# Transformer block: rotary projections, two attention branches, gated mix, convolutional feed-forward

A Trainium2 kernel in Tile, and a series of changes to it. Each change is traced through the code, then its result is given.

The kernel computes projections with seven block products in place of eight, each operand split by ACT and DVE into a high and a low F32R part and multiplied by three matmuls. In the pair loop, `seven_q` traces pair n's products on the PE while `put_w` splits pair n+1's weights into six `wpool` slots and one `xw0` slot, and `rotate_q` and `store_q` finish pair n-1 and write `qk_d`. Tile's dependencies order readers and writers; `in_turn` adds edges only on ACT and DVE, placing each block's instructions behind the last ones of the block before. Later, `load_a` and `load_b` read `qk_d` for the two attention branches. Their outputs are gated and mixed, and a feed-forward stage with convolution follows.

## The inputs

The reference program's inputs, by name, type and shape:

~~~text
x: float32 [1, 1024, 1024]
positions: int32 [1, 1024]
pre_mix_g: float32 [1, 1024]
w_in: float32 [1, 1024, 8192]
diff_lambda: float32 [1, 4, 64]
diff_head_g: float32 [1, 128]
w_a_out: float32 [1, 512, 1024]
w_b_out: float32 [1, 512, 1024]
w_mix_out: float32 [1, 1024, 1024]
post_mix_g: float32 [1, 1024]
pre_ffn_g: float32 [1, 1024]
w_up: float32 [1, 1024, 5632]
conv_w: float32 [1, 3, 5632]
conv_b: float32 [1, 5632]
w_down: float32 [1, 2816, 1024]
post_ffn_g: float32 [1, 1024]
~~~

## The kernel

This version passes the check below. Parts that the changes do not touch are left out, as marked.

~~~python
import functools
import itertools
import math
from contextlib import ExitStack, contextmanager, nullcontext
import numpy as np
import concourse.bacc as bacc
import concourse.bass as bass
import concourse.tile as tile
from concourse import mybir
from concourse._compat import with_exitstack
from concourse.bass_utils import run_bass_kernel_spmd
from concourse.masks import make_identity
F32 = mybir.dt.float32
F32R = mybir.dt.float32r
I32 = mybir.dt.int32
AF = mybir.ActivationFunctionType
ALU = mybir.AluOpType
AX = mybir.AxisListType
PSUM = bass.MemoryType.PSUM
DRAM = bass.MemoryType.DRAM
P = 128
S = 1024
D = 1024
KC = D // P
AH, QK = 4, 64
BG, BH = 3, 4
DIL = (1, 4, 8)
FF = 2816
NF = FF // P
EPS = 1e-6
THETA = 10000.0
LAM_INIT = 0.8 - 0.6 * math.exp(0.0)
MAGIC = 12582912.0
# ... lines 34 to 36 left out
NEG = -1.0e30
FULL = 3
NH = NF // 2
AHEAD, T1_AT, LAST = 4, 5, 7
MIX_UNITS = {3: (0,), 4: (1,), 5: (2, 4), 6: (5,), 7: (6, 3, 7)}
START_GATES, B_GATES = 8, (4, 5, 4, 5, 5, 5, 4, 5, 5, 5, 4, 5)
A_FILLS = ("gpggg", "gpgvgg", "wgpggg", "xgPgVgg")
SLOTS = 18
LEFT_PAD = 48
XT_BUFS, NORM_AT, ANGLES_AT, SINES_AT, TABLES_AT, STORE_AT = 6, 14, 25, 33, 34, {35: 0, 36: 3, 39: 2, 41: 1}
K_FIRST = (4, 0, 5, 1, 6, 2, 7, 3)
RSQRT_MAGIC = float(0x5F3759DF)
QA, KA, VA, QB, KB, VB, GT = 0, 512, 1024, 1536, 3072, 4608, 6144
def plan():
    order = []
    for h in range(AH):
        order += [QA + h * P, KA + h * P]
    for h in range(BH):
        for g in range(BG):
            order += [QB + g * 512 + h * P, KB + g * 512 + h * P]
    order += [GT + i * P for i in range(2 * KC)]
    return order
class Joined:
    def __init__(self, tiles):
        self.tiles = tiles
    def __getitem__(self, at):
        rows, cols = at
        n = cols.start // 512
        return self.tiles[n][rows, cols.start - n * 512 : cols.stop - n * 512]
@with_exitstack
def trunk(ctx: ExitStack, tc: tile.TileContext, a, out):
    nc = tc.nc
    dma = nc.sync.dma_start
    def open_pool(stack, name, bufs=1, side="left", **kw):
        if "space" not in kw:
            kw.update(side=side, reuse_waits="tile")
        return stack.enter_context(tc.tile_pool(name=name, bufs=bufs, **kw))
    edge = open_pool(ctx, "edge", side="right").tile([P, 24], F32, name="edge")
# ... lines 75 to 81 left out
    def psum(dt=F32, pool=acc, tag="acc"):
        return pool.tile([P, 512], dt, tag=tag, name=tag)
    raws_in = []
    def slot_w(pool=None, bufs=6):
        return [(pool or wpool).tile([P, 512], F32R, tag=t, name=n, bufs=bufs) for t, n in (("wh", "whi"), ("wl", "wlo"))]
    def load_raw(src, tag="raw", width=512, parts=1):
        raw = (raws_in[-1].tile([P, 512], F32, tag=tag, name="raw") if isinstance(tag, str) else tag)[:, :width]
        if src is None:
            return raw
        if parts > 1:
            for c in range(0, width, width // parts):
                dma(raw[:, c : c + width // parts], src[:, c : c + width // parts])
            return raw
        to = raw if src.dtype == F32 else raw.bitcast(I32)
        dma(to if len(src.shape) == 2 else to.rearrange("p (b c) -> p b c", c=src.shape[-1]), src)
        return raw
    def load_unit(src, pool=None, tag="w", bufs=3, scale=None):
        if pool:
            hi, lo = (pool.tile([P, 1024], F32R, tag=t, name=n, bufs=bufs) for t, n in zip(tag, ("whi", "wlo")))
# ... lines 101 to 109 left out
        return hi, lo
    def sub(eng, lo, src, hi):
        eng.tensor_tensor(lo, src, hi.bitcast(F32), op=ALU.subtract)
    def split(hi, lo, src, eng=None):
        copy = nc.scalar.activation(hi, src, AF.Copy)
        sub(eng or nc.vector, lo, src, hi)
        return copy.ins
    def mm3(o, sh, sl, mh, ml, first, last, on=False):
        nc.tensor.matmul(o, sh, mh, start=first, stop=False, skip_group_check=on)
        nc.tensor.matmul(o, sl, mh, start=False, stop=False, skip_group_check=on)
        return nc.tensor.matmul(o, sh, ml, start=False, stop=last, skip_group_check=on).ins
    def rsqrt(ss, n, pool, tag, eps=EPS):
        width = ss.shape[-1]
        v, y, w = (pool.tile([P, width], F32, tag=tag + c, name=tag + c) for c in "vyw")
# ... lines 124 to 140 left out
    def rsqrt_row(x, y):
        v, r, w = (tiny.tile([P, 1], F32, tag="r1" + c, name="r1" + c) for c in "vyw")
# ... lines 143 to 151 left out
    def unscaled(g):
        nc.vector.tensor_scalar(g, g, -0.5 / D, None, op0=ALU.mult)
    def halves():
        return [slice(i * 512, (i + 1) * 512) for i in range(2)]
    ident = const.tile([P, P], F32, name="ident")
    make_identity(nc, ident)
    ones = const.tile([P, LEFT_PAD], F32, name="ones")
# ... lines 159 to 161 left out
    ghead = const.tile([P, 1], F32, name="ghead")
    tab_d = dram.tile([3, P, S], F32, name="tab_d")
    oa_d = dram.tile([AH, P, S], F32, name="oa_d")
    ob_d = dram.tile([BH, P, S], F32, name="ob_d")
    og_d = dram.tile([BH, BG, P, S], F32, name="og_d")
    st_d = dram.tile([BH, BG, 2, S], F32, name="st_d")
    e_d = dram.tile([BH, BG, S], F32, name="e_d")
    v_d = dram.tile([S, 2048], F32, name="v_d")
    gt_d = dram.tile([2 * KC, P, S], F32, name="gt_d")
    x2_d = dram.tile([S, D], F32, name="x2_d")
    c_d = dram.tile([NF, P, S], F32, name="c_d")
    qk_d = dram.tile([2 * (AH + BG * BH), 2, P, S], F32, name="qk_d")
# ... lines 174 to 177 left out
    xh = xg.tile([P, KC, S], F32R, name="xh")
    xl = xg.tile([P, KC, S], F32R, name="xl")
# ... lines 180 to 190 left out
    def put_gate(i, sl, ps):
        t = rt.tile([P, 512], F32, tag="t2", name="gate")
        nc.vector.tensor_tensor(t, ps, rstd_row[:, sl], op=ALU.mult)
        nc.scalar.dma_start(gt_d[i][:, sl], t)
    def gate(i):
        return proj_t(GT + i * P, lambda half, sl, ps: put_gate(i, sl, ps))
# ... lines 197 to 199 left out
    def behind_marks():
        with ExitStack() as stack:
            for ins in marks.values():
                stack.enter_context(tc.issue_after(ins))
            yield
    tail = {}
    @contextmanager
    def in_turn():
        with ExitStack() as stack:
            for ins in tail.values():
                stack.enter_context(tc.issue_after(ins))
            last = nc.cur_bb.bb.instructions[-1]
            yield
            traced = nc.cur_bb.bb.instructions
            start = next(k for k in reversed(range(len(traced))) if traced[k] is last) + 1
            for ins in traced[start:]:
                if ins.engine in (nc.scalar.engine, nc.vector.engine):
                    tail[str(ins.engine)] = ins
    def later(n, fn, ahead=30):
        due.append((clock[0] + n, fn, ahead))
        due.sort(key=lambda d: d[0])
    def do_due():
        _, fn, ahead = due.pop(0)
        with tc.high_priority(offset=ahead) if ahead else nullcontext():
            fn()
    def jobs(todo, weight=lambda i: 1):
        for i, fn in enumerate(todo):
            with tc.high_priority(offset=30):
# ... lines 228 to 234 left out
    def rest_due(weight):
        n = len(due)
        while due:
            do_due()
            yield weight / n
# ... lines 240 to 257 left out
    rstd_row = open_pool(attn, "row", side="right").tile([P, S], F32, name="rstd_row")
# ... lines 259 to 262 left out
    t4, t2, t3 = ([xw0.tile([P, 4, 512], F32R, tag=n + p, name=n + p) for p in "hl"] for n in ("t4", "t2", "t3"))
    st_tb = ExitStack()
    tb = open_pool(st_tb, "tb", side="right")
    def wide(tag, name, shape=(P, S)):
        return (tabs if tag in ("sin", "cos") else tb).tile(list(shape), F32, tag=tag, name=name)
    kq, tq = [slice(i * 4, (i + 1) * 4) for i in range(2)], halves()
    b11, b12, b21, b22 = ([t[:, k, t_] for t in (xh, xl)] for k in kq for t_ in tq)
    def f32(v):
        return v.bitcast(F32)
    def tt(o, x, y, op=ALU.subtract):
        nc.vector.tensor_tensor(o, x, y, op=op)
    def slot(name, shape=(P, S), dt=F32R):
        return slots.tile(list(shape), dt, tag="slot", name=name, bufs=SLOTS)
    def angles(pos, sin_of, cos_of, tmp):
        ang = tmp.tile([P, S], F32, tag="ang", name="ang")
        kk = tmp.tile([P, S], F32, tag="kk", name="kk")
# ... lines 279 to 281 left out
        for dst, off in ((sin_of, 0.0), (cos_of, 0.25)):
# ... lines 283 to 285 left out
            nc.vector.scalar_tensor_tensor(dst, kk, -C2, dst, op0=ALU.mult, op1=ALU.add)
            nc.vector.scalar_tensor_tensor(dst, kk, -C3, dst, op0=ALU.mult, op1=ALU.add)
            shift = off * 2 * math.pi
            nc.vector.tensor_scalar(dst, dst, 3.1415925 - shift, -3.1415925 - shift, op0=ALU.min, op1=ALU.max)
    nlam = const.tile([P, 1], F32, name="nlam")
    t1_raw = [tb.tile([P, 2, 512], F32, tag=t, name="t1") for t in ("kk", "ang")]
    def plus(out, x, g, y, op):
        nc.vector.scalar_tensor_tensor(out, x, g, y, op0=ALU.mult, op1=op)
    def split_x(k, sl, src):
        g = gpre[:, k : k + 1]
        nc.scalar.activation(xh[:, k, sl], src, AF.Copy, scale=g)
        plus(xl[:, k, sl], src, g, f32(xh[:, k, sl]), ALU.subtract)
    def sums_x(k, low, high):
        g1, g2 = gpre[:, k : k + 1], gpre[:, k + 4 : k + 5]
        e, o = (wide(t, t, (P, 2, 512)) for t in ("sin", "cos"))
        nt1 = t1_raw[k // 2][:, k % 2]
        nc.scalar.activation(e[:, 0], low[:, 512:], AF.Copy, scale=g1)
        plus(nt1, low[:, :512], g1, e[:, 0], ALU.subtract)
        nc.scalar.activation(b12[0][:, k], nt1, AF.Copy, scale=-1.0)
        plus(b12[1][:, k], nt1, -1.0, f32(b12[0][:, k]), ALU.subtract)
        plus(o[:, 0], high[:, 512:], g2, nt1, ALU.add)
        split(t2[0][:, k], t2[1][:, k], o[:, 0])
        plus(e[:, 1], high[:, 512:], g2, e[:, 0], ALU.subtract)
        split(t3[0][:, k], t3[1][:, k], e[:, 1])
        plus(o[:, 1], high[:, :512], g2, o[:, 0], ALU.subtract)
        split(t4[0][:, k], t4[1][:, k], o[:, 1])
        split_x(k + 4, halves()[1], high[:, 512:])
    ssx = tb.tile([P, 8], F32, name="ssx")
    rows_x = []
    def norm_x(m):
# ... lines 316 to 319 left out
        if m < 8:
            rows_x.append(wide(("kk", "ang", "sin", "cos")[m % 4], "rows"))
            nc.gpsimd.dma_start(rows_x[m], a["x"][m * P : (m + 1) * P])
        if m == 10:
            nc.vector.tensor_copy(rstd, rsqrt(ssx, D, tb, "rx"))
    def make_sines(*tab):
        nc.scalar.activation(tab[0], tab[0], AF.Sin)
        nc.scalar.activation(tab[1], tab[1], AF.Sin, bias=half_pi)
    def turn_norms():
        spread = rstd_row.rearrange("p (m q) -> p m q", q=P)
        nc.vector.tensor_copy(spread, rstd.unsqueeze(2).to_broadcast([P, 8, P]))
        for half, sl in enumerate(halves()):
            row = psum(F32, ps_s, "s")
            for b in range(4):
                nc.tensor.transpose(row[:, b * P : (b + 1) * P], spread[:, half * 4 + b], ident)
            nc.scalar.activation(rstd_row[:, sl], row, AF.Copy)
    def scale_tables(*tab):
        neg = tb.tile([P, S], F32, tag="kk", name="neg")
        for sl in halves():
            plus(neg[:, sl], tab[0][:, sl], -1.0, rstd_row[:, sl], ALU.mult)
            tt(tab[0][:, sl], tab[0][:, sl], rstd_row[:, sl], ALU.mult)
            tt(tab[1][:, sl], tab[1][:, sl], rstd_row[:, sl], ALU.mult)
        for t, to in zip((tab[1], tab[0], neg), tab_d):
            nc.gpsimd.dma_start(to, t)
    def lambda_scale():
# ... lines 345 to 348 left out
        ls, le = (tiny.tile([P, 2], F32, tag="mx", name="ls") for _ in range(2))
# ... lines 350 to 353 left out
    with ExitStack() as st_y:
# ... lines 355 to 359 left out
        def turns(pattern, *ps):
            ks = [iter(range(4)) for _ in ps]
            return [(ps[c], 1, next(ks[c])) for c in pattern]
        steps_v += [("p1", 1, k) for k in range(4)] + turns((0, 0, 1, 0, 1, 0, 1, 1), "p5", "p6")
        steps_v += turns((0, 0, 1, 1, 1, 1, 0, 0), "p3", "p7") + [("p4", 1, k) for k in range(4)]
        wz = [t[:, k % 2] for t in [wv.tile([P, 2, 512], F32, tag=f"wz{i}", name="wz") for i in range(2)] for k in range(2)]
        ready, got_v = {}, {}
        tags = rt_tags = itertools.cycle(("raw", "t1", "t2"))
        def more_tags():
            for tag in itertools.cycle(("ang", "kk", "sin", "cos")):
                t = wide(tag, "raw")
                for sl in halves():
                    yield t[:, sl]
                    yield next(rt_tags)
        def new_y(name, pool=None):
            return [(pool or yv).tile([P, 512], F32, tag=f"y{name}{m}", name="yv") for m in range(4)]
        def fetch_v(n):
            p, i, k = steps_v[n]
            which = {"p1": ((0, 0),), "p2": ((0, 1),), "p5": ((1, 0), (1, 1)), "p6": ((0, 0),), "p7": ((0, 0), (1, 0)),
                     "p4": ((1, 1),), "p3": ((0, 1),)}[p]
            got_v[n] = [load_raw(a["w_v"][j * 4 + k][:, (2 * i + c) * 512 : (2 * i + c + 1) * 512], next(tags), parts=1 if n else 2)
                        for c, j in which]
        def ready_v(n, w=512):
            p, _, k = steps_v[n]
            raw = got_v.pop(n)
            src = wz[k] if p in ("p5", "p6", "p3") else raw[0]
            if p == "p5":
# ... lines 387 to 391 left out
            if p == "p3":
                tt(src, raw[0], src)
            ready[n] = slot_w()
            for c in range(0, 512, w):
                marks["ACT"] = split(*(t[:, c : c + w] for t in ready[n]), src[:, c : c + w])
        def take_v(p, i, m, ps):
            r0, r1 = (rstd[:, j * 4 + m : j * 4 + m + 1] for j in range(2))
            def copy(to, r):
                if i:
                    nc.scalar.activation(to, ps, AF.Copy, scale=r)
                else:
                    nc.scalar.activation(to, ps, AF.Copy)
            def add(to, r):
                if i:
                    plus(to, ps, r, to, ALU.add)
                else:
                    tt(to, ps, to, ALU.add)
            if p == "p2":
                nc.scalar.activation(quarter[0, i][m], ps, AF.Copy)
            if p == "p1":
                tt(quarter[0, i][m], ps, quarter[0, i][m], ALU.add)
# ... lines 413 to 422 left out
        def put_v(q, i, scale):
            c, j = q // 2, q % 2
            for m in range(4):
                y, tk = quarter[q, i][m], j * 4 + m
                if scale:
                    nc.vector.tensor_scalar(y, y, rstd[:, tk : tk + 1], None, op0=ALU.mult)
                nc.gpsimd.dma_start(v_d[tk * P : (tk + 1) * P, (2 * i + c) * 512 : (2 * i + c + 1) * 512], y)
        quarter = {(0, i): new_y(f"a{i}") for i in range(2)}
        banks = {}
        def step_v(n):
# ... lines 433 to 438 left out
            use = banks[p in ("p1", "p6", "p7", "p4")]
            wh, wl = ready.pop(n)
            for m in range(4):
                tk = slice(m * P, (m + 1) * P)
# ... lines 443 to 451 left out
        with ExitStack() as st0:
            prep = open_pool(st0, "prep")
            xts = {}
            def load_x(j, half, parts=(512,)):
                if half == 0:
                    xts[j] = prep.tile([P, S], F32, tag="xt", name="xt", bufs=XT_BUFS)
# ... lines 458 to 464 left out
            for _ in range(5):
                nc.tensor.matmul(idle[:, :256], zeros[:, :P], zeros[:, :256], start=True, stop=True)
            nc.scalar.activation(rstd[:, 0:1], ones[:, 0:1], AF.Copy)
            for j in range(KC):
                fetch_v(j)
                parts = (512,) if j else (128, 384)
# ... lines 471 to 496 left out
            for n in range(10, 12):
                ready_v(n)
        yw = open_pool(st_y, "yw")
        made, fetched = 12, 14
        places_y = {("p6", 1): (1, "a0", yv), ("p5", 1): (3, "b3", yw), ("p4", 1): (2, "b2", yw)}
        quarter.update({(q, 0): new_y(f"b{q}", yw) for q in range(1, 4)})
        pairs = [order.index(QA + h * P) // 2 for h in range(AH)]
        pairs += [order.index(QB + g * 512 + h * P) // 2 for p in range(2) for g in range(BG) for h in (2 * p, 2 * p + 1)]
        sums_q, ws_q = {}, {}
        slots_q = itertools.repeat(slot_w)
        wide_s = []
        def sum_tile():
            if not wide_s:
                wide_s.extend(t[:, k] for t in [wv.tile([P, 2, 512], F32, tag=f"wz{i}", name="s") for i in range(2)] for k in range(2))
            return wide_s.pop(0)
        def quarters(n):
            return [w_in[2 * pairs[n] + c][:, sl] for c in range(2) for sl in halves()]
        def begin(src, scale=None):
            t = sum_tile()
            if scale:
                nc.scalar.activation(t, src, AF.Copy, scale=scale)
            else:
                dma(t, src)
            return t
        def add_to(t, src):
            nc.gpsimd.dma_start(t, src, accum_op=ALU.add)
        def sums_a(n):
            d11, d12, d21, d22 = quarters(n)
            to = sums_q[n] = {"a11": load_raw(d11, "raw"), "s1": begin(d21), "a22": load_raw(d22, "t1"), "a12": load_raw(d12, "t2")}
            to["s3"] = begin(to["s1"], -1.0)
            to["s2"] = begin(to["a11"], -1.0)
            add_to(to["s1"], d22)
            add_to(to["s3"], d11)
            add_to(to["s2"], to["s1"])
        def sums_b(n):
            _, d12, _, _ = quarters(n)
            to = sums_q[n]
            to["s4"] = begin(to["s2"], -1.0)
            add_to(to["s4"], d12)
        def put_w(n, *names):
            for name in names if n < len(pairs) else ():
                t = ws_q.setdefault(n, {})[name] = next(slots_q)()
                split(*t, sums_q[n][name])
        for n in range(8, len(steps_v)):
            p, i, k = steps_v[n]
# ... lines 542 to 555 left out
            if n == ANGLES_AT:
                pos = [load_raw(a["positions"][sl].partition_broadcast(P), next(tags)) for sl in halves()]
                args = [wide(n_, n_) for n_ in ("sin", "cos")]
                angles(pos, *args, tb)
            if n in STORE_AT:
                put_v(STORE_AT[n], 0, True)
# ... lines 562 to 571 left out
            if n == len(steps_v) - 3:
                with in_turn():
                    put_w(0, "a11")
            if n == len(steps_v) - 1:
                with in_turn():
                    sums_b(0)
                    put_w(0, "a22", "a12")
            with in_turn() if n >= len(steps_v) - 4 else nullcontext():
                step_v(n)
            if n == len(steps_v) - 1:
                with in_turn():
                    put_w(0, "s2", "s3", "s1")
                    slots_q = iter([lambda: slot_w(xw0, 1)])
                    put_w(0, "s4")
            if k == 3 and i and p in ("p1", "p7", "p4", "p3"):
                put_v({"p1": 0, "p7": 3, "p4": 2, "p3": 1}[p], 1, p == "p1")
    st_tb.close()
    with ExitStack() as st_q:
        pq = open_pool(st_q, "pq")
        sum_tile = lambda: pq.tile([P, 512], F32, tag="s", name="s", bufs=8)
        ops_q = dict(p1=("a11", b11), p6=("s2", t2), p2=("a12", b21), p7=("s3", t3), p5=("s1", b12), p4=("a22", t4), p3=("s4", b22))
        slots_q = itertools.cycle([slot_w] * 6 + [lambda: slot_w(xw0, 1)])
        banks_q = itertools.cycle([lambda q=q, t=t: psum(F32, q, t) for q, t in
                                   ((pt, "pt"), (pt, "pt"), (ps_s, "s"), (ps_s, "s"), (acc, "acc"), (acc, "acc"), (acc, "acc"), (ps_o, "o"))])
        def rotate_q(n, c, u):
            sw = pq.tile([P, S], F32, tag="sw", name="sw", bufs=2)
            for src, dst in ((up_half, low_half), (low_half, up_half)):
                nc.scalar.activation(sw[dst], u[src], AF.Copy)
            nc.vector.tensor_tensor(u, u, tab[0], op=ALU.mult)
            nc.vector.tensor_tensor(sw, sw, tab[1], op=ALU.mult)
            nc.vector.tensor_tensor(u, u, sw, op=ALU.add)
        def store_q(n, c, u):
            head, dil = pairs[n], 1 if pairs[n] < AH else DIL[(pairs[n] - AH) % BG]
            hi, lo = (pq.tile([P, S], F32R, tag=t, name=t, bufs=2) for t in ("qkh", "qkl"))
            if dil == 1:
                split(hi, lo, u)
            else:
                split(*(t.rearrange("p (r i) -> p r i", r=dil) for t in (hi, lo)), u.rearrange("p (i r) -> p r i", r=dil))
            for i, t in enumerate((hi, lo)):
                if head >= AH:
                    dma(qk_d[2 * head + c, i], f32(t))
                for b in range(4 if head < AH else 0):
                    to = (b % 2 * 2 + b // 2) * 32
                    dma(qk_d[2 * head + c, i, to : to + 32], f32(t[b * 32 : (b + 1) * 32]))
        def quick(fn, *args, **kw):
            with tc.high_priority(offset=60):
                return fn(*args, **kw)
        def seven_q(n, ws):
            us = [pq.tile([P, S], F32, tag="u", name="u", bufs=4) for _ in range(2)]
            c11, c12, c21, c22 = (u[:, sl] for u in us for sl in halves())
            def made(p, bank=None):
                w, x = ops_q[p]
                first = bank is None
                bank = next(banks_q)() if first else bank
                for k in range(4):
                    c = slice(k * P, (k + 1) * P)
                    mm3(bank, ws[w][0][:, c], ws[w][1][:, c], x[0][:, k], x[1][:, k], first and k == 0, k == 3, not first)
                return bank
            add = functools.partial(quick, nc.vector.tensor_tensor, op=ALU.add)
            copy = functools.partial(quick, nc.scalar.activation, func=AF.Copy)
            m1 = made("p1")
            copy(c11, m1)
            yield
            m4 = made("p4")
            made("p2", m1)
            m6 = made("p6")
            add(c12, m6, c11)
            copy(c11, m1)
            yield
            m7 = made("p7")
            add(c22, m7, c12)
            add(c21, m4, c22)
            yield
            m5 = made("p5")
            add(c22, m5, c22)
            yield us
            made("p3", m5)
            add(c12, m5, c12)
            yield
        def load_tabs(first, n):
            cos, sin = (wide(t, t) for t in ("cos", "sin"))
            for q in range(0, P, n):
                to = slice(q, q + n)
                dma(cos[to], tab_d[0][first : first + n])
                dma(sin[to], tab_d[1 if q >= 64 else 2][first : first + n])
            return cos, sin
        tab = load_tabs(64, 32)
        up_half, low_half = slice(0, 64), slice(64, 128)
        before, old = None, None
        for n in range(len(pairs) + 1):
            fresh = n < len(pairs)
            made_q = seven_q(n, ws_q.pop(n)) if fresh else iter([None] * 5)
            if n == AH + 1:
                tab = load_tabs(0, 64)
            next(made_q)
            if n:
                next(before)
                with in_turn():
                    rotate_q(n - 1, 1, old[1])
            with in_turn():
                if n == 0:
                    sums_a(1)
                    sums_b(1)
                put_w(n + 1, "a11")
                for m, fn in ((n + 1, sums_b), (n + 2, sums_a)) if n else ((2, sums_a),):
                    if m < len(pairs):
                        fn(m)
            if n:
                with in_turn():
                    store_q(n - 1, 1, old[1])
            next(made_q)
            if n:
                with in_turn():
                    rotate_q(n - 1, 0, old[0])
            with in_turn():
                put_w(n + 1, "a22", "a12")
            next(made_q)
            if n:
                with in_turn():
                    store_q(n - 1, 0, old[0])
            with in_turn():
                put_w(n + 1, "s2", "s3")
            old = next(made_q)
            if n == len(pairs) - 1:
                again = [load_raw(a["xT"][k][:, 512:], t) for k, t in enumerate(("raw", "t1", "t2", "raw"))]
                with in_turn():
                    for k in range(4):
                        split_x(k, halves()[1], again[k])
            with in_turn():
                put_w(n + 1, "s1", "s4")
            before = made_q
    st_v.close()
    slots = open_pool(attn, "slots", side="right")
    def fetch_values(dil, c):
        n = S // dil // P
        src = v_d[:, c : c + 256].rearrange("(ih p r) c -> p r ih c", r=dil, ih=n)
        vs = [slot("vperm", (P, 4, 256), F32) for _ in range(2)]
        for i, v in enumerate(vs):
            if dil == 1:
                dma(v, src[:, 0, i * 4 : (i + 1) * 4])
                continue
# ... lines 713 to 715 left out
    def split_values(vs, res):
        with behind_marks():
            for v in vs:
                res.append(v_tiles())
                split(*res[-1], v)
    def v_tiles():
        return [slot(t, (P, 4, 256)) for t in ("vh", "vl")]
    def turned(blocks, pool, bufs):
# ... lines 724 to 727 left out
        o = pool.tile([P, 2, 512], F32R, tag="pt", name="pt", bufs=bufs)
        split(o[:, 0, :w], o[:, 1, :w], ps[:, :w])
        return o[:, :, :w].rearrange("p t (n q) -> p t n q", q=P)
    def pv(o, vs, uses, hh, first, last):
        c = slice(hh * P, (hh + 1) * P)
        for n, (b, q0, q1, t) in enumerate(uses):
            for part in range(2):
                nc.tensor.matmul(o[:, q0 : q1 + 1], vs[b // 4][0][:, b % 4, c], t[:, part], start=first and n == part == 0,
                                 stop=False)
        for n, (b, q0, q1, t) in enumerate(reversed(uses), 1):
# ... lines 738 to 740 left out
    mask_a = wk_a.tile([P, 512], F32, name="mask_a")
# ... lines 742 to 746 left out
    def load_a(h, res):
        q0, q1, k0, k1, l0, l1 = (slot(n) for n in ("q0", "q1", "k0", "k1", "l0", "l1"))
        res += [q0, q1, k0, k1, l0, l1]
        (qh, ql), (kh, kl) = ([qk_d[2 * h + c, i] for i in range(2)] for c in range(2))
        for to, src in ((q0[u], qh[u]), (q0[v], ql[u]), (k0[u], kh[u]), (k0[v], kh[u]), (l0[u], kl[u]), (l0[v], kl[u]),
                        (q1[v], qh[v]), (q1[u], ql[v]), (k1[u], kh[v]), (k1[v], kh[v]), (l1[u], kl[v]), (l1[v], kl[v])):
            dma(f32(to), src)
    def attend_a(h, i, ops, vs, out_sb, pair):
        q0, q1, k0, k1, l0, l1 = ops
        scale = QK ** -0.5
        if i // 4 not in out_sb:
            out_sb[i // 4] = (wk_a.tile([P, 512], F32, tag="osb", name="osb", bufs=2),
                              tiny.tile([P, 4], F32, tag="eps4", name="eps4", bufs=2))
# ... lines 760 to 763 left out
        mx = tiny.tile([P, 2, 2], F32, tag="mx", name="mx")
        sc = []
        for c, (qq, kk, ll) in enumerate(((q0, k0, l0), (q1, k1, l1))):
            s_sb = wk_a.tile([P, S], F32, tag="s", name="s", bufs=4)
            sc.append(s_sb)
            for n, (c0, c1) in enumerate(chunks):
                ps = psum(F32, ps_s, "s")[:, : c1 - c0]
                front = nc.tensor.matmul(ps, qq[:, qs], kk[:, c0:c1], start=True, stop=False)
                if c == n == 0:
                    scored(front.ins)
# ... lines 774 to 780 left out
        den = tiny.tile([P, 2], F32, tag="den", name="den")
# ... lines 782 to 785 left out
        ratio = tiny.tile([P, 1], F32, tag="ratio", name="ratio")
        rc = tiny.tile([P, 1], F32, tag="rc", name="rc")
# ... lines 788 to 797 left out
        def turn(g):
            t = turned([two[n][:, b * P : (b + 1) * P] for b, n in groups[g]], wk_a, 3)
            for b in {b for b, _ in groups[g]}:
                at = [x for x, (bb, _) in enumerate(groups[g]) if bb == b]
                ts[b] = t[:, :, at[0] : at[-1] + 1]
        def add(b):
# ... lines 804 to 807 left out
            if b == i - 1:
                o = osb[:, (i % 4 - 1) * P : (i % 4 + 1) * P].rearrange("p (n q) -> p n q", n=2)
                nc.scalar.activation(o, po[0], AF.Copy)
                if i % 4 == 1:
                    head_norm(h, i // 4, osb, eps4)
        def do(*todo):
            def fn():
                for f, x in todo:
                    f(x)
            return fn
# ... lines 818 to 826 left out
    def head_norm(h, half, osb, eps4):
        sq = wk_a.tile([P, 512], F32, tag="hn", name="sq", bufs=1)
# ... lines 829 to 831 left out
        def sums():
# ... lines 833 to 837 left out
            spread.append(wk_a.tile([P, 4, P], F32, tag="hn", name="spread", bufs=1))
            nc.vector.tensor_copy(spread[0], r.unsqueeze(2).to_broadcast([P, 4, P]))
        def norm():
            rr = psum(F32, pt, "pt")
            for b in range(4):
                nc.tensor.transpose(rr[:, b * P : (b + 1) * P], spread[0][:, b], ident)
            nc.vector.tensor_tensor(osb, rr, osb, op=ALU.mult)
            dma(oa_d[h][:, cols], osb)
        later(1, sums)
        later(3, norm)
    supply = itertools.chain(*(gate(i) for i in range(2 * KC)))
    scores = [None, None]
    def gates(n):
# ... lines 851 to 858 left out
    def scored(ins):
        scores[:] = scores[1], ins
    def run(gen):
        for _ in gen:
            pass
    wk_b = []
    def load_b(g, h, res):
        ops = [slot(n) for n in ("qh", "ql", "kh", "kl")]
        res += ops
        at = order.index(QB + g * 512 + h * P)
        for n, t in enumerate(ops):
            dma(f32(t), qk_d[at + n // 2, n % 2])
    steps = [(pair, g, h) for pair in range(2) for g in range(BG) for h in (2 * pair, 2 * pair + 1)]
    ops_b = {s: [] for s in steps}
    vs_b = {s[:2]: [] for s in steps}
    def once(fn):
        fn()
        yield 0
    got_b = {}
    def fetch_b(pair, g):
        got_b[pair, g] = fetch_values(DIL[g], 512 + g * 512 + pair * 256)
    def split_b(pair, g):
        split_values(got_b.pop((pair, g)), vs_b[pair, g])
    def a_weight(i):
        return i + 5 if i % 2 else i + 1
    with st_a:
        ops = [[] for _ in range(AH)]
        vs = [[] for _ in range(AH // 2)]
        of_first = fetch_values(1, 0)
        vs[0] += [v_tiles() for _ in range(2)]
        load_a(0, ops[0])
        run(gates(START_GATES)[0])
        with behind_marks():
            for to, raw in zip(vs[0], of_first):
                split(*to, raw)
        of_pair = []
        for h in range(AH):
            out_sb, pair = {}, []
            todo = [functools.partial(attend_a, h, i, ops[h], vs[h // 2], out_sb, pair) for i in (6, 7, 4, 5, 2, 3, 0, 1)]
            kinds = {
                "p": lambda: (once(lambda: load_a(h + 1, ops[h + 1])), 0),
                "v": lambda: (once(lambda: of_pair.extend(fetch_values(1, 256))), 0),
                "w": lambda: (once(lambda: split_values(of_pair, vs[1])), 0),
                "g": lambda: gates(4),
                "P": lambda: (once(lambda: load_b(0, 0, ops_b[steps[0]])), 0),
                "x": lambda: (once(lambda: fetch_b(0, 0)), 0),
                "V": lambda: (once(lambda: split_b(0, 0)), 0),
            }
            fills = [kinds[c]() for c in A_FILLS[h]]
            if h + 1 < AH:
                interleave(jobs(todo, a_weight), 52, *fills)
            else:
                interleave(itertools.chain(jobs(todo, a_weight), rest_due(12)), 64, *fills)
    st_b = ExitStack()
    wk_b.append(open_pool(st_b, "work_b", side="right"))
    mask_b = wk_b[0].tile([P, 2 * P], F32, name="mask_b")
# ... lines 915 to 920 left out
    mask_2 = wk_b[0].tile([P, P], F32, name="mask_2")
# ... lines 922 to 925 left out
    def attend_b(g, h, jj, ops, vs, sbs):
        qh, ql, kh, kl = ops
        scale = P ** -0.5
        if jj == 0:
            sbs.append(wk_b[0].tile([P, S], F32, tag="osb", name="osb", bufs=1))
            sbs.append(tiny.tile([P, 2, 8], F32, tag="stat", name="stat", bufs=3))
# ... lines 932 to 945 left out
        s_sb = wk_b[0].tile([P, 512], F32, tag="bs", name="bs", bufs=2)
# ... lines 947 to 964 left out
        def turn():
            t = turned([s_sb[:, c : c + P] for bs in blocks for _, _, c in bs], wk_b[0], 2)
            n = 0
            for bs in blocks:
                uses.append((bs[0][1], bs[0][0], bs[-1][0], t[:, :, n : n + len(bs)]))
                n += len(bs)
# ... lines 971 to 993 left out
    def put_stats(g, to, stat):
        n = 16 if g == 0 else 4
        ps = psum(F32, pt, "pt")[:n]
        rows = wk_b[0].tile([P, 512], F32, tag="rows", name="rows", bufs=1)[:n]
# ... lines 998 to 1006 left out
    def merge(h, to=None):
        got = {}
        def load_stats():
            r = got["r"] = merges.tile([P, BG, 2, 8], F32, tag="mr", name="mr", bufs=2)
            side(r, st_d[h].rearrange("g a (p c) -> p g a c", c=8))
        def weigh():
            with behind_marks():
                weigh_now()
        def weigh_now():
            r = got["r"]
            nm, den = r[:, :, 0], r[:, :, 1]
            m = merges.tile([P, 8], F32, tag="mm", name="mm", bufs=2)
            nc.vector.tensor_tensor(m, nm[:, 0], nm[:, 1], op=ALU.min)
            nc.vector.tensor_tensor(m, m, nm[:, 2], op=ALU.min)
            e = merges.tile([P, BG, 8], F32, tag="me", name="me", bufs=2)
# ... lines 1022 to 1024 left out
            f = merges.tile([P, BG, 8], F32, tag="mf", name="mf", bufs=2)
# ... lines 1026 to 1032 left out
        def load(half):
            sl = halves()[half]
            wt = wk_b[0].tile([P, BG, 512], F32, tag="mw", name="mw", bufs=1)
            for g in range(BG):
                side(wt[:, g], e_d[h, g, sl].partition_broadcast(P))
            og = wk_b[0].tile([P, BG, 512], F32, tag="og", name="og", bufs=1)
            side(og, og_d[h].rearrange("g p s -> p g s")[:, :, sl])
            got[half] = wt, og
        def add(half):
            with behind_marks():
                add_now(half)
        def add_now(half):
# ... lines 1045 to 1048 left out
            o = wk_b[0].tile([P, 512], F32, tag="om", name="om", bufs=1)
# ... lines 1050 to 1054 left out
        def both():
            add(0)
            load(1)
# ... lines 1058 to 1063 left out
        def split_o():
            with behind_marks():
                split(o[0][h], o[1][h], t)
        later(n, split_o)
    ots = []
    def load_ots():
        for h in range(2):
            ots.append(slot("ot", dt=F32))
            dma(ots[h], oa_d[h])
# ... lines 1073 to 1104 left out
    ya = [ym.tile([P, S], F32, tag=f"y{d}", name=f"ya{d}") for d in range(KC)]
    mid_b = open_pool(st_o, "mid_b")
    ob += [[mid_b.tile([P, S], F32R, tag=f"{n}{h}", name=n) for h in range(BH)] for n in ("obh", "obl")]
    def branch(w_out, o, first, gate_tile, get_psum, scale=None):
        gts = []
        for d2 in range(KC // 2):
# ... lines 1111 to 1130 left out
    def gate_slot():
        tag = next(first_gls, None)
        return tabs.tile([P, S], F32, tag=tag, name="gl") if tag else slot("gl", dt=F32)
# ... lines 1134 to 1146 left out
    mh = mixp.tile([P, KC, S], F32R, name="mh")
    ml = mixp.tile([P, KC, S], F32R, name="ml")
    uf = open_pool(st_x, "uf", side="right")
    psums = itertools.cycle([lambda: psum(), lambda: psum(F32, acc2, "acc2")])
    def any_psum():
        return next(psums)()
    with st2:
        wm = open_pool(st2, "wm", side="right")
        us = [None] * 8
        with st_o:
            gp = open_pool(st_o, "gates_b", side="right")
            def gate_tile():
                return gp.tile([P, S], F32, tag="gl", name="gl", bufs=4)
# ... lines 1160 to 1167 left out
        gpost = res.tile([P, D], F32, name="gpost", bufs=1)
        dma(gpost, a["post_mix_g"].partition_broadcast(P))
        unscaled(gpost)
        gpre2 = res.tile([P, D], F32, name="gpre2", bufs=1)
# ... lines 1172 to 1193 left out
        for m in range(8):
            tk = slice(m * P, (m + 1) * P)
            x2 = res.tile([P, D], F32, tag="x2", name="x2")
            dma(x2, a["x"][tk, :])
            hn = res.tile([P, D], F32, tag="hn", name="hn", bufs=3)
            sm = tiny.tile([P, 2], F32, tag="sm", name="sm")
# ... lines 1200 to 1216 left out
            s2 = tiny.tile([P, 1], F32, tag="ss1", name="ss2")
# ... lines 1218 to 1221 left out
        cw = uf.tile([P, 2 * NF + 4, 4], F32, name="cw")
        dma(cw[:, : 2 * NF], a["conv"])
        def new_u(pool=uf):
            u = pool.tile([P, 2 + S + 30], F32, tag="u", name="u", bufs=2)
            nc.gpsimd.memset(u[:, 0:2], 0.0)
            return u[:, : 2 + S]
# ... lines 1228 to 1248 left out
    def gated(f, us):
        cs = []
        for part, u in enumerate(us):
            col = f + part * NF
            c = cv.tile([P, S], F32, tag="c", name="c", bufs=3)
# ... lines 1254 to 1271 left out
    def new_sum(name, x, ys, eng=None):
        t = raw_sums[name] = sums.tile([P, 4, 512], F32, tag=name, name=name)
        f = f32
        if isinstance(ys, list):
            d = sums.tile([P, 4, 512], F32, tag="d", name="d")
# ... lines 1277 to 1282 left out
    def split_sum(name, to=None):
        to = to or [xw.tile([P, 4, 512], F32R, tag=name + p, name=name + p) for p in "hl"]
        pieces.extend(functools.partial(split, *(t[:, k] for t in to), raw_sums[name][:, k]) for k in range(4))
        return to
# ... lines 1287 to 1309 left out
    def weights(f, ws=(), a1=()):
# ... lines 1311 to 1313 left out
        def put(name, src):
            if name not in ws:
                ws[name] = slot_w(wb if len(ws) % 2 else None)
                split(*ws[name], src)
        def combined(name, x, y, op):
            t = mid.tile([P, 512], F32, tag="s", name=name, bufs=4)
            nc.vector.tensor_tensor(t, x, y, op=op)
            return t
# ... lines 1322 to 1338 left out
        def made(p):
            if p not in got:
                w, x = ops[p]
                got[p] = any_psum()
                for k in range(4):
                    c = slice(k * P, (k + 1) * P)
                    mm3(got[p], ws[w][0][:, c], ws[w][1][:, c], x[0][:, k], x[1][:, k], k == 0, k == 3)
            return got[p]
        def plus(to, p, x):
            nc.vector.tensor_tensor(to, made(p), x, op=ALU.add)
# ... lines 1349 to 1359 left out
    def g_at(i, j, f):
        return c_d[j * NH + f][:, halves()[i]]
    def w_at(j, k, f):
        return a["w_down"][j * NH + f][:, halves()[k]]
    operands = {}
    def put(step, *srcs):
        operands[step] = []
        for src in srcs:
            operands[step].append(next(places)())
            split(*operands[step][-1], src)
# ... lines 1370 to 1384 left out
    def row(name, stack, side):
        pool = open_pool(stack, name, side=side)
        return [pool.tile([P, 512], F32, tag=f"{name}{f}", name=name) for f in range(NH)]
# ... lines 1388 to 1392 left out
    gpost2 = yp.tile([P, D], F32, name="gpost2")
    ys = [yp.tile([P, D], F32, tag=f"y{m}", name="y") for m in range(8)]
    bv = row("bv", st_bv, "left")
    def around():
        for n in itertools.count():
            yield (lambda: slot_w(dw, 5)) if n % 11 < 5 else slot_w
# ... lines 1399 to 1448 left out
    def product(n, m):
        p, f = steps[n]
        (gh, gl), (wh, wl) = operands[n]
        tk = slice(m * P, (m + 1) * P)
        nc.tensor.matmul(banks[m], gh[:, tk], wh, start=f == 0, stop=False)
        nc.tensor.matmul(banks[m], gl[:, tk], wh, start=False, stop=False)
        nc.tensor.matmul(banks[m], gh[:, tk], wl, start=False, stop=f == NH - 1)
# ... lines 1456 to 1473 left out
    def sum_squares(y, to):
        sq = norms.tile([P, 512], F32, tag="sq", name="sq", bufs=2)
        nc.scalar.activation(sq, y, AF.Square, accum_out=to)
    def load_x2(r):
        x2 = norms.tile([P, D], F32, tag="x2", name="x2", bufs=3)
        dma(x2, x2_d[r * P : (r + 1) * P, :])
        return x2
    r4 = []
    def norm_first():
        tt(s4[:, 0], s4[:, 0], s4[:, 1], ALU.add)
        r4.extend(rsqrt_row(s4[:, 0, m : m + 1], None) for m in range(4))
    def finish(m):
        x2 = load_x2(m)
        nc.vector.tensor_tensor(ys[m], ys[m], gpost2, op=ALU.mult)
        nc.vector.scalar_tensor_tensor(x2, ys[m], r4[m], x2, op0=ALU.mult, op1=ALU.add)
        dma(out[m * P : (m + 1) * P, :], x2)
    sums = [tiny.tile([P, 2], F32, tag="sm", name="sd") for _ in range(4)]
    prepared = loaded = 0
    def reach(n, upto, fn):
        while n < min(upto, len(steps)):
            fn(n)
            n += 1
        return n
    for n, (p, f) in enumerate(steps):
# ... lines 1498 to 1510 left out
            def wider():
                for n in range(16):
                    yield (lambda: slot_w(more, 5)) if n % 3 == 0 and n < 15 else next(old)
                yield from old
# ... lines 1515 to 1517 left out
        if p == "p2" and f == 0:
            st_az.close()
            norms = open_pool(ctx, "norms", side="right")
            s4 = norms.tile([P, 2, 4], F32, name="s4")
# ... lines 1522 to 1552 left out
def units(w, rows, cols):
    return np.ascontiguousarray(w.reshape(rows, P, cols).transpose(1, 0, 2)).reshape(P, rows * cols)
# ... lines 1555 to 1588 left out
def kernel(**inputs):
    arrays = layout(inputs)
    nc = bacc.Bacc("TRN2", target_bir_lowering=False, num_devices=1, dynamic_dma_scratch_size=1024)
    args = {k: nc.dram_tensor(f"in_{k}", v.shape, mybir.dt.from_np(v.dtype), kind="ExternalInput").ap()
            for k, v in arrays.items()}
    out = nc.dram_tensor("out_0", (S, D), F32, kind="ExternalOutput").ap()
# ... lines 1595 to 1599 left out
~~~

## The check

Each version is built for the chip and then run in the instruction-level simulator with its race detector on. The run must end, and the outputs must be finite and agree with the reference within bounds. A version can fail by a data race (a PSUM bank conflict among them), a semaphore race, a deadlock, NaN or inf, wrong values, a read of memory that it has not written, or a refusal by the build. The simulator fills memory that was never written with NaN and refuses most reads of bytes that still belong to an earlier tile. Tile gives a tile its slot at its first write; tiles of one tag take their slots in the order in which the code first writes them, while other ready work may be reordered; a deadlock over slots is found when the kernel is built.

## Change 1, to the kernel above

~~~diff
--- before.py
+++ after.py
@@ -590,7 +590,7 @@
         pq = open_pool(st_q, "pq")
         sum_tile = lambda: pq.tile([P, 512], F32, tag="s", name="s", bufs=8)
         ops_q = dict(p1=("a11", b11), p6=("s2", t2), p2=("a12", b21), p7=("s3", t3), p5=("s1", b12), p4=("a22", t4), p3=("s4", b22))
-        slots_q = itertools.cycle([slot_w] * 6 + [lambda: slot_w(xw0, 1)])
+        slots_q = itertools.cycle([lambda: slot_w(xw0, 1)] + [slot_w] * 6)
         banks_q = itertools.cycle([lambda q=q, t=t: psum(F32, q, t) for q, t in
                                    ((pt, "pt"), (pt, "pt"), (ps_s, "s"), (ps_s, "s"), (acc, "acc"), (acc, "acc"), (acc, "acc"), (ps_o, "o"))])
         def rotate_q(n, c, u):
@@ -672,7 +672,7 @@
                 if n == 0:
                     sums_a(1)
                     sums_b(1)
-                put_w(n + 1, "a11")
+                put_w(n + 1, "a11", "a22")
                 for m, fn in ((n + 1, sums_b), (n + 2, sums_a)) if n else ((2, sums_a),):
                     if m < len(pairs):
                         fn(m)
@@ -684,13 +684,13 @@
                 with in_turn():
                     rotate_q(n - 1, 0, old[0])
             with in_turn():
-                put_w(n + 1, "a22", "a12")
+                put_w(n + 1, "a12", "s2")
             next(made_q)
             if n:
                 with in_turn():
                     store_q(n - 1, 0, old[0])
             with in_turn():
-                put_w(n + 1, "s2", "s3")
+                put_w(n + 1, "s3", "s1")
             old = next(made_q)
             if n == len(pairs) - 1:
                 again = [load_raw(a["xT"][k][:, 512:], t) for k, t in enumerate(("raw", "t1", "t2", "raw"))]
@@ -698,7 +698,7 @@
                     for k in range(4):
                         split_x(k, halves()[1], again[k])
             with in_turn():
-                put_w(n + 1, "s1", "s4")
+                put_w(n + 1, "s4")
             before = made_q
     st_v.close()
     slots = open_pool(attn, "slots", side="right")
~~~

The change rotates `slots_q` so that `a11` takes the `slot_w(xw0, 1)` slot, and moves `a22`, `s2` and `s1` one block earlier in the pair loop. Two things are to be checked: whether pair 1's `a11` can get the `xw0` slot from pair 0's `s4` without blocking that pair's `p3`, and whether `a22` of pair n+1 finds a `wpool` slot without holding back pair n's `p4`.

Pair 0's `s4` fills the only `xw0` slot before the loop. Its reader is `made("p3", m5)`, which `next(before)` traces in iteration 1, while pair 1's `a11` asks for the slot in iteration 0. That `p3` needs `s4`, `b22` and bank `m5` after `add(c22, m5, c22)`. The `quick` copies and adds are traced outside `in_turn`, so none stands behind the waiting split, and `p3` opens no new tile. It runs and frees the slot. From pair 2 on, `a11` follows `p1` of the pair before, already traced.

`wpool` has six slots per tag. Pair 1's `a22` takes the one that `p1` freed. From n = 1, pair n fills all six with `a22`, `a12`, `s2`, `s3`, `s1` and `s4`, so the next `a22` waits for `p4` of pair n. `p4` needs a written `a22`, `t4` and a bank; `tail` holds only ACT and DVE instructions, so no matmul queues behind the split. `s1` and `s4` wait for `p5` and `p3` of pair n, which need pair n's written weights, their moving operands, a bank and `u` slots that `store_q` of pair n-2 gave back.

Verdict: it passes the check.

Result: the version passed the check.

## Change 2, to the kernel above

~~~diff
--- before.py
+++ after.py
@@ -617,7 +617,7 @@
             with tc.high_priority(offset=60):
                 return fn(*args, **kw)
         def seven_q(n, ws):
-            us = [pq.tile([P, S], F32, tag="u", name="u", bufs=4) for _ in range(2)]
+            us = [pq.tile([P, S], F32, tag="u", name="u", bufs=4) for _ in range(2)][:: -1 if n // 2 % 2 else 1]
             c11, c12, c21, c22 = (u[:, sl] for u in us for sl in halves())
             def made(p, bank=None):
                 w, x = ops_q[p]
@@ -653,16 +653,15 @@
             for q in range(0, P, n):
                 to = slice(q, q + n)
                 dma(cos[to], tab_d[0][first : first + n])
-                dma(sin[to], tab_d[1 if q >= 64 else 2][first : first + n])
+                dma(sin[to], tab_d[1 if q < 64 else 2][first : first + n])
             return cos, sin
-        tab = load_tabs(64, 32)
+        tab = load_tabs(0, 64)
         up_half, low_half = slice(0, 64), slice(64, 128)
         before, old = None, None
-        for n in range(len(pairs) + 1):
-            fresh = n < len(pairs)
-            made_q = seven_q(n, ws_q.pop(n)) if fresh else iter([None] * 5)
-            if n == AH + 1:
-                tab = load_tabs(0, 64)
+        for n in range(len(pairs)):
+            made_q = seven_q(n, ws_q.pop(n))
+            if n == 2:
+                tab = load_tabs(64, 32)
             next(made_q)
             if n:
                 next(before)
~~~

The change reverses `us` for alternate groups of two pairs, alters which tables and `sin` signs `load_tabs` gives each pair, and ends the loop at `len(pairs)`. Two things are to be checked: whether each pair is rotated by the `tab` rows and sign that its head needs, and whether the last pair still gets its `p3`, `rotate_q` and `store_q` before `qk_d` is read.

`rotate_q` in iteration n serves pair n-1. `store_q` rearranges 32-row blocks for heads below `AH`, so pairs 0 to 3 need the 32-row tables and the others the 64-row ones. Here iteration 1 gives pair 0 `load_tabs(0, 64)`, and iterations 2 to 15 give pairs 1 to 14 `load_tabs(64, 32)`. `scale_tables` stores cosine, sine and `neg`, so the new test on `q` also inverts both signs. Both are wrong values, but values are compared only once a run has ended. Reversing `us` is harmless: `c11` still lies in the `us[0]` that is yielded.

The loop now runs n = 0 to 15. `next(before)`, `rotate_q` and `store_q` therefore reach pairs 0 to 14, and pair 15's `p3` is never traced. `pairs[15]` is g = 2, h = 3, at position 8 + 2 * 11 = 30 of `order`, so nothing writes `qk_d[30]` or `qk_d[31]`. `load_b(2, 3)` computes `at` = 30 and loads these blocks, each 128 by 1024 never-written elements. The simulator holds NaN there, and the read meets it during the run.

Verdict: it produces NaN or inf.

Result: the version produced NaN or inf.

~~~text
NonfiniteError: qk_d_95 has 131072 nan elements, 100%
~~~

## Change 3, on top of change 1

~~~diff
--- before.py
+++ after.py
@@ -590,7 +590,7 @@
         pq = open_pool(st_q, "pq")
         sum_tile = lambda: pq.tile([P, 512], F32, tag="s", name="s", bufs=8)
         ops_q = dict(p1=("a11", b11), p6=("s2", t2), p2=("a12", b21), p7=("s3", t3), p5=("s1", b12), p4=("a22", t4), p3=("s4", b22))
-        slots_q = itertools.cycle([lambda: slot_w(xw0, 1)] + [slot_w] * 6)
+        slots_q = itertools.cycle([slot_w] * 6 + [lambda: slot_w(xw0, 1)])
         banks_q = itertools.cycle([lambda q=q, t=t: psum(F32, q, t) for q, t in
                                    ((pt, "pt"), (pt, "pt"), (ps_s, "s"), (ps_s, "s"), (acc, "acc"), (acc, "acc"), (acc, "acc"), (ps_o, "o"))])
         def rotate_q(n, c, u):
~~~

The change puts the `slot_w(xw0, 1)` entry back at the end of the `slots_q` cycle, keeping the earlier order of the `put_w` calls. Two things are to be checked: whether `a22` of pair n+1 can wait for a `wpool` slot without blocking pair n's `p4` through `in_turn`, and whether `s1` of pair n+1 can likewise wait for the slot that pair n's `p5` frees.

The cycle hands pair n's `a11`, `a22`, `a12`, `s2`, `s3` and `s1` the six `wpool` slots and its `s4` the `xw0` slot: seven draws for seven weights. In iteration n, `a11` of pair n+1 takes the slot that `p1` freed. `a22` finds the other five held and waits for `p4`, traced by the following `next(made_q)`. `p4` needs pair n's `a22`, `t4` and a bank. `in_turn` puts edges only on ACT and DVE instructions inside its blocks; the matmuls and `quick` calls are traced outside them, so `p4` passes the waiting split.

`p4`, `p2` and `p6` free slots for `a22`, `a12` and `s2`, and `p7` frees one for `s3`. `s1` of pair n+1 is traced before `p5` of pair n and waits for it. `p5` needs pair n's `s1`, `b12` and a bank, none of them behind that split. `s4` then waits in `xw0` for `p3` of pair n. The adds around `p3` write `u` tiles, whose slots `store_q` of pair n-2 released one iteration earlier. Every wait ends.

Verdict: it passes the check.

Result: the version passed the check.

## Change 4, on top of change 1

~~~diff
--- before.py
+++ after.py
@@ -698,7 +698,7 @@
                     for k in range(4):
                         split_x(k, halves()[1], again[k])
             with in_turn():
-                put_w(n + 1, "s4")
+                put_w(n + 1, "s1", "s4")
             before = made_q
     st_v.close()
     slots = open_pool(attn, "slots", side="right")
~~~

The change adds `s1` to the last `put_w` of each pair, so `s1` is split twice and eight slots are drawn per pair from a cycle of seven. Two things are to be checked: whether every weight that the shifted `slots_q` sends to `xw0` or `wpool` can get a slot without a circular wait, and whether `p5` reads a fully written `s1` whose source in `sums_q` is still intact.

Draw j of pair m has index 8(m-1)+j, and multiples of 7 go to `xw0`. Its holders are `s4` of pair 0, `a11` and `s4` of pair 1, then one each: second `s1`, first `s1`, `s3`, `s2`, `a12`, `a22` of pairs 2 to 7, then `a11` and `s4` of pair 8, and the run repeats. Each is released by a product of its own pair, except the first `s1` of pairs 3 and 10, which no matmul reads and which goes back after its split. When a split of pair n+1 waits, pair n's weights are all written, and its products, outside `in_turn`, can all finish. Some waits fall on the pair's own tiles: in `wpool`, `s4` of pairs 3 and 10 meets six tiles of its own pair, and in `xw0`, `s4` of pairs 1, 8 and 15 meets its own `a11`; in each case `p1` of that pair, whose `a11` is written, frees a slot.

The second `put_w` rebinds `ws_q[n + 1]["s1"]` before the loop pops the dictionary for `seven_q`, so `p5` reads a tile that `split` filled. Its source is one of eight `s` slots, four per pair. The tile is held until the second split has read it, and `sums_a` of pair n+3 is traced an iteration later.

Verdict: it passes the check.

Result: the version passed the check.
